# A change to a kernel

A Trainium2 kernel in raw Bass. Each change is traced through the code before it is run; then its result is given, and at the end why.

## The inputs

From the reference program:

~~~python
D_MODEL = 1024
BATCH = 1
SEQ = 256
DEPTH = 2
MLA_HEADS = 8
QK_NOPE = 64
QK_ROPE = 32
V_HEAD = 64
Q_LORA = 256
KV_LORA = 256
ROPE_THETA = 10000.0
ATTN_BLOCK = 128
SC_GROUPS = 8
SC_WIDTH = 512
SC_K = 3
CF_GROUPS = 8
CF_WIDTH = 512
CF_K = 31
GM_GROUPS = 4
GM_WIDTH = 512
GM_CHUNK = 128
N_BRANCH = 4
FFN_HIDDEN = -(-8 * D_MODEL // (3 * 256)) * 256
N_IN = Q_LORA + KV_LORA + QK_ROPE + 3 * SC_WIDTH + 2 * CF_WIDTH + 2 * GM_WIDTH + N_BRANCH * D_MODEL
EPS = 1e-6
CHUNK = 64
N_MEM = 256
NORM_EPS = 1e-6
NEG_INF = -1e30
RWKV_HEADS = 8
RWKV_HEAD_DIM = 64
RWKV_DIM = RWKV_HEADS * RWKV_HEAD_DIM
RWKV_DECAY_RANK = 64
RWKV_A_RANK = 64
RWKV_V_RANK = 32
RWKV_GATE_RANK = 128
RWKV_LNX_EPS = 1e-5 * RWKV_HEAD_DIM
RWKV_SIZES = (RWKV_DIM, RWKV_DIM, RWKV_DIM, RWKV_DECAY_RANK, RWKV_A_RANK, RWKV_GATE_RANK)
RWKV_COLS = sum(RWKV_SIZES)
DSA_HEADS = 8
DSA_HEAD_DIM = 64
DSA_DIM = DSA_HEADS * DSA_HEAD_DIM
IDX_HEADS = 8
IDX_DIM = 64
DSA_TOPK_MAX = 256
Q_BLOCK = 128
def setup_inputs(seed=0):
    out = dict(first_inputs(seed))
    for name, value in second_inputs(seed + 1).items():
        if name != "x":
            out[name + "_2"] = value
    return out
def setup_inputs(seed=0):
    import zlib
    import numpy as np
    out = dict(_drawn_inputs(seed))
    spreads = {}
    factors = {'mla_q_norm': 7.928,
     'mla_kv_norm': 5.704,
     'cf_conv_b': 2.674,
     'cf_ln_b': 4.345,
     'gm_ln_b': 3.812,
     'gm_bs': 5.0,
     'gate_b': 4.464,
     'norm_mix_2': 5.937,
     'rwkv_w2_2': 25.582,
     'rwkv_a0_2': 8.0,
     'rwkv_v0_2': 3.642,
     'rwkv_kk_2': 64.0,
     'rwkv_ka_2': 8.0,
     'rwkv_lnx_g_2': 64.0,
     'rwkv_lnx_b_2': 64.0,
     'dsa_q_norm_2': 55.007,
     'dsa_k_norm_2': 58.519,
     'idx_k_norm_2': 50.946,
     'norm_mem_2': 34.821,
     'mem_tok_norm_2': 31.7,
     'mem_q_norm_2': 33.262,
     'mem_k_norm_2': 33.202,
     'norm_ffn_2': 37.293,
     'moe_bias_2': 58.528,
     'rwkv_w0_2': 3.644}
    for name, (base, spread) in spreads.items():
        noise = np.random.default_rng([zlib.crc32(name.encode()), seed]).standard_normal(out[name].shape)
        drawn = base * np.exp(spread * noise) if base else spread * noise
        out[name] = jnp.asarray(drawn.astype(out[name].dtype))
    for name, factor in factors.items():
        out[name] = (out[name] * factor).astype(out[name].dtype)
    return out
~~~

## The kernel

This version passes the check below. Parts that the changes do not touch are left out, as marked.

~~~python
import numpy as np
from contextlib import ExitStack
import concourse.bass as bass
from concourse import mybir
S = 256
F32 = mybir.dt.float32
F32R = mybir.dt.float32r
I32 = mybir.dt.int32
U32 = mybir.dt.uint32
ALU = mybir.AluOpType
ACT = mybir.ActivationFunctionType
AXX = mybir.AxisListType.X
MUL, ADD, SUB, MAX, MIN = ALU.mult, ALU.add, ALU.subtract, ALU.max, ALU.min
# ... lines 14 to 24 left out
    off, at = {}, 0
    for l in range(2):
        for key, _, n in VECS1 + VECS2:
# ... lines 28 to 32 left out
    def __init__(self, kind):
        self.kind = kind
class Space:
    def __init__(self, v, i, free):
        self.v, self.i, self.free, self.out = v, i, free, "held"
class Ring:
    def __init__(self, views):
        self.views, self.now, self.i = views, [None] * len(views), 0
    def take(self):
        n = len(self.views)
        i = next(j % n for j in range(self.i, self.i + n) if self.now[j % n] is None or self.now[j % n].out != "held")
        self.i = (i + 1) % n
        self.now[i] = Space(self.views[i], i, self.now[i].out if self.now[i] else None)
        return self.now[i]
class Signals:
    def __init__(self, nc, ctx):
        self.nc, self.ctx, self.sem, self.count = nc, ctx, {}, {}
    def next(self, name, inc=1):
        if name not in self.sem:
            self.sem[name] = self.ctx.enter_context(self.nc.semaphore(name))
            self.count[name] = 0
        self.count[name] += inc
        return self.sem[name], self.count[name]
class Engine:
    def __init__(self, e, own):
        self.e, self.own, self.n, self.seen = e, own, 0, {}
    def wait_ge(self, *signals):
        for sem, value in flat(signals):
            if self.seen.get(sem.name, 0) < value:
                self.e.wait_ge(sem, value)
                self.seen[sem.name] = value
    def tick(self, ins):
        ins.then_inc(self.own)
        self.n += 1
        return self.own, self.n
# ... lines 68 to 75 left out
def weave(gens, weights, beside=iter(()), at=()):
    gens = [[g, w, 0.0] for g, w in zip(gens, weights)]
    at, turns = list(at), 0
    while gens:
        while at and at[0] <= turns:
            at.pop(0)
            next(beside, None)
        turns += 1
        gens.sort(key=lambda a: a[2])
        a = gens[0]
        try:
            a[2] += a[1] * (next(a[0]) or 1)
        except StopIteration:
            gens.pop(0)
    drive(beside)
# ... lines 91 to 97 left out
def together(*gens):
    gens = list(gens)
    while gens:
        for g in list(gens):
            try:
                next(g)
            except StopIteration:
                gens.remove(g)
        yield
def drive(g):
    for _ in g:
        pass
def finish(g):
    while True:
        try:
            next(g)
        except StopIteration as e:
            return e.value
# ... lines 116 to 126 left out
def build(nc, ctx, ins, out):
    P = Signals(nc, ctx)
# ... lines 129 to 131 left out
    SLOT, NRAW, NSPL, AHEAD, AHEAD_TILE = 1024, 4, 4, 2, 4
# ... lines 133 to 135 left out
    X = sb("X", 2048)
    HH = sb("HH", 2048, F32R)
    HL = sb("HL", 2048, F32R)
    VEC = sb("VEC", NVEC)
    CST = sb("CST", NCST)
    ROPE = sb("ROPE", 512)
    SC = sb("SC", 6 * 512)
    ST = sb("ST", 64)
    S8 = sb("S8", 32)
    RS = sb("RS", 4 * 48)
# ... lines 146 to 150 left out
    PS = [ctx.enter_context(nc.psum_tensor(f"ps{i}", [128, 512], F32)) for i in range(8)]
    Gb = Ring(PS[0:4])
    Ab = Ring(PS[4:8])
    Scr = Ring([SC[:, i * 512:(i + 1) * 512] for i in range(6)])
    Stat = Ring([ST[:, i * 4:(i + 1) * 4] for i in range(16)])
# ... lines 156 to 167 left out
    def pair(ap):
        return ap.rearrange("p (t s) -> p t s", s=S)
# ... lines 170 to 172 left out
    h2 = [pair(t[:, :]) for t in (HH, HL)]
    def vec(key, l, i=0, n=1):
        o = VO[key, l] + i
        return VEC[:, o:o + n]
    placed = [0]
    def big(off, *shape, dt=F32):
        n = int(np.prod(shape))
        assert off + n <= ARENA, (off, shape)
        placed[0] += 1
        v = nc.alloc_sbuf_tensor_at(f"b{placed[0]}_{off}", [128, n], dt, offset=arena_at + 4 * off)[:, :]
        if len(shape) == 1:
            return v
        if len(shape) == 2:
            return v.rearrange("p (a b) -> p a b", b=shape[1])
        if len(shape) == 3:
            return v.rearrange("p (a b c) -> p a b c", b=shape[1], c=shape[2])
        return v.rearrange("p (a b c d) -> p a b c d", b=shape[1], c=shape[2], d=shape[3])
# ... lines 190 to 194 left out
    def kcols(split):
        return lambda k: (split[0][:, k, :], split[1][:, k, :])
    def step(kind):
        st = Step(kind)
        steps.append(st)
        return st
    def bank(ring):
        b = ring.take()
        b.ps = b.v
        b.full = None
        return b
    def a_bank(full=True):
        b = bank(Ab)
        b.at = b.i + 4
        if full:
            b.full = P.next(f"ps{b.at}_full")
        return b
    def emptied(b):
        b.out = P.next(f"ps{b.at}_out")
        return b.out
    units, marks = [], [0]
    class Slots:
        def __init__(self, views):
            self.slots, self.i = [], -1
            self.more(views, None)
# ... lines 220 to 224 left out
        def take(self):
            self.i = (self.i + 1) % len(self.slots)
            return self.i, self.slots[self.i]
    def used_by(hi, lo, free):
        a = Step("use")
        a.hi, a.lo, a.free = hi, lo, free
# ... lines 231 to 234 left out
    def unit(arr, b0, m, k0, k1):
        return unit_of(arr[b0:b0 + m, :, k0 * 128:k1 * 128].rearrange("b p n -> p b n"), m, (k1 - k0) * 128)
    def unit_of(src, m, n, rows=None):
        u = Step("unit")
        u.i = len(units)
        u.src, u.m, u.n, u.rows, u.gains = src, m, n, rows, None
        f, raw = raws.take()
        _, split = splits.take()
        u.raw_after, u.split_after, raw.last, split.last = raw.last, split.last, u, u
# ... lines 244 to 246 left out
        u.free = None
        w = u.m * u.n
        u.buf = raw.v[:, 0:w]
        u.whi, u.wlo = [x[:, 0:w] for x in split.v]
# ... lines 251 to 256 left out
    def piece(u, col, t, k0, k1):
        p = Step("piece")
        p.u, p.col, p.t, p.k0, p.k1 = u, col, t, k0, k1
        p.mark = P.next("gemm")
        u.free = p.mark
        return p
    def gemm(kind, banks, kt, rhs, rdy, fields, ending=False, closing=False):
        wide = SLOT // (kt * 128) if kt <= 4 else 1
        for n, blocks in enumerate(banks):
# ... lines 266 to 287 left out
    def pairs(arr, b0, nb):
        return [[(arr, b) for b in range(i, min(i + 2, b0 + nb))] for i in range(b0, b0 + nb, 2)]
    def split(dst, src, rdy, fac=1.0):
        st = step("split")
        st.dst, st.src, st.rdy, st.fac = dst, src, rdy, fac
        st.hi, st.lo = P.next("sp_hi"), P.next("sp_lo")
        return [st.hi, st.lo]
    def sums(src, nt, fold=True):
        o = Step("sums")
        o.src, o.nt, o.bk, o.wait, o.end = src, nt, a_bank(full=False), [], None
# ... lines 298 to 300 left out
        st = step("sums")
        st.o, st.sq, st.first, st.last, st.us, st.rdy = o, sq, first, last, (0, 1), sq.done
        o.end = st.done = P.next("sums")
        sq.sc.out = st.done
    def sums_half(o, sq, u):
        st = step("sums")
        st.o, st.sq, st.first, st.last, st.us, st.rdy = o, sq, False, u == 1, (u,), sq.done
        o.end = st.done = sq.sc.out = P.next("sums")
    def fold_in(o, sq):
        st = step("fold")
        st.sc, st.sq, st.before = o.total.sc, sq, o.total.done
        st.done = sq.sc.out = P.next("fold")
        o.total = st
    def sums_pe(o, keep=0):
        while len(o.wait) > keep:
            sq = o.wait.pop(0)
# ... lines 317 to 327 left out
    def sums_pair(o, t0, rdy, keep=1):
        st = step("square")
        st.sc, st.src, st.t0, st.rdy = Scr.take(), o.src[:, t0:t0 + 2, :], t0, rdy
        st.done = P.next("square")
        o.wait.append(st)
        sums_pe(o, keep)
    def mean_rs(src, nt, scale, eps, rdy, final=1.0, o=None):
# ... lines 335 to 342 left out
        st = mean(o, scale, eps, final)
        yield
        return spread(st)
    def mean(o, scale, eps, final=1.0):
        st = step("mean")
        st.o, st.scale, st.eps, st.final, st.sc = o, scale, eps, final, Scr.take()
        emptied(o.bk)
        st.rs = P.next("rs")
        return st
    def spread(mn):
        st = step("spread")
        st.bk, st.sc, st.rdy = a_bank(), mn.sc, mn.rs
        mn.sc.out = st.bk.full
        return st.bk
    def head_rs(kind, src, nt, scale, eps, rdy, fields, heads=2, floor=None):
        w = heads
        bk = a_bank(full=False)
        for t0 in range(0, nt, 2):
            st = step("hsums")
            st.m, st.t0, st.w, st.bk, st.rdy = min(2, nt - t0), t0, w, bk, rdy
            st.sc, st.src = Scr.take(), src[:, t0:t0 + st.m, :]
            st.sq, st.done = P.next("square"), P.next("sums")
            st.sc.out = st.done
# ... lines 366 to 372 stand in the diff
        done = []
        for t0 in range(0, nt, 2):
            st = step(kind)
            st.m, st.t0, st.w, st.bk, st.sc, st.rdy, st.src = min(2, nt - t0), t0, w, a_bank(), hr.sc, hr.rs, src
            fields(st)
# ... lines 378 to 383 stand in the diff
        for t in range(0, nt, 2):
            st = step("scaled")
            st.src, st.t, st.gains, st.bk, st.sc, st.rdy = src, t, [vec(gkey, l, t + u) for u in range(2)], bk, Scr.take(), rdy
# ... lines 387 to 394 left out
    HEADS = [("nmp", 0, 0), ("nfp", 0, 13312), ("nmp", 1, 0), ("nfp", 1, 13312), ("nmix", 0, 27824),
# ... lines 396 to 403 left out
    def x_parts(p):
        if stage_no[0] >= len(HEADS):
            return None
        key, l, _ = HEADS[stage_no[0]]
        st = step("x_parts")
        st.p, st.gains = p, [vec(key, l, 2 * p + u) for u in range(2)]
        st.rdy = x_ready[p] if isinstance(x_ready[p], list) else [x_ready[p]] * 2
        st.dst = [d[:, 2 * p:2 * p + 2, :] for d in xg[0]]
        st.hi, st.lo = [P.next("xp_hi") for _ in range(2)], [P.next("xp_lo") for _ in range(2)]
# ... lines 413 to 415 left out
    def x_low(xp, us=(0, 1)):
        if xp is not None:
            st = step("x_low")
            st.xp, st.us = xp, us
    def x_squares(p):
        if p == 0:
# ... lines 422 to 444 stand in the diff
            for n, (b, us, pieces) in enumerate(self.jobs):
                st = step(self.kind + "_w")
                st.bk = b
                then.append(fields(n, st))
                if raw is not None:
                    raw_fields(st, raw)
                elif st.bk.out == "held":
                    emptied(st.bk)
                if n == ahead:
                    step("first_units").split_to = self.jobs[-1][1][-1].i + 1 + 2 * AHEAD
            while then:
                then = [g for g in [f() for f in then if f is not None] if g is not None]
    def raw_fields(st, raw):
        st.rsb = raw.rsb
# ... lines 459 to 461 left out
    def start(kind, banks, fields, parts, ahead=None):
        raw = Step("raw")
        raw.key, raw.l, _ = HEADS[stage_no[0]]
# ... lines 465 to 473 left out
        raw.rhs, raw.rdy = kcols(xg[0]), dict(xg_rdy)
        w = Wide(kind, banks, raw.rhs, raw.rdy)
        for k0, k1 in zip(parts, parts[1:]):
# ... lines 477 to 489 left out
        bk = spread(mn)
        st = step("rsb")
        st.bk, st.war = bk, list(rsb_read)
# ... lines 493 to 499 left out
    def gemm_late(kind, banks, rhs, rdy, fields):
        w = Wide(kind, banks[:2], rhs, rdy)
        w.part(0, 6)
        yield
        w.part(6, 8)
        w.take_out(fields, None)
        yield
        yield from gemm(kind, banks[2:], 8, rhs, rdy, lambda n, st: fields(n + 2, st), True)
# ... lines 508 to 513 left out
        toks, before = {}, None
# ... lines 515 to 532 left out
        bk = spread(mn)
        step("first_units").split_to = len(units) + 4
        sc = [Scr.take() for _ in range(4)]
        mul = []
        def scale(t0, n, last=False):
# ... lines 538 to 549 left out
        first = add()
# ... lines 551 to 570 left out
    def y_out(Y, key, l, war, ys, yd):
        last = []
        def f(n, st):
            sq = st.sq = Step("square")
# ... lines 575 to 594 left out
    def ld(queue, slot, dst, src, rdy=None):
        st = step("load")
        st.dst, st.src, st.rdy, st.queue = dst, src, rdy, queue
        st.done = P.next("ld_" + slot, 16)
        return st.done
    def take_up(dst, src, war=None):
# ... lines 601 to 603 left out
    def attention(nh, q, kk, scale, v, dst, dv, rdy, nks=(256, 256), pen=None):
        kept, turned, done = {}, {}, []
        for h in range(nh + 2):
            if h < nh:
# ... lines 608 to 620 left out
                kept[h] = st
                yield
            if h >= 2:
                g = h - 2
                tu = turned.pop(g)
                st = step("att_out")
                st.turn, st.nks, st.bk, st.v, st.dst, st.dv, st.g = tu, nks, a_bank(), v, dst(g), dv, g
                tu.sc.out = st.bk.full
                done.append(emptied(st.bk))
                yield
            if 1 <= h <= nh:
                g = h - 1
                s = kept.pop(g)
# ... lines 634 to 647 left out
    WM = [1.0, 1.4]
    def rope_tables(pos, freq, tables):
        first = step("rope_load")
        first.sc, first.sc2 = Scr.take(), Scr.take()
        first.pos, first.freq, first.ld = pos.partition_broadcast(128), freq, P.next("ld_pos", 16)
# ... lines 653 to 661 left out
        st = step("rope_sin")
        st.o, st.ang, st.done = table.o, table.ang, P.next("rope")
        return st.done
    rope = [None, []]
    def block1_mix(l):
# ... lines 667 to 670 left out
        QT = big(11264, 8, S)
        KT = big(13312, 8, S)
        V = big(15360, 2, 512)
        O = big(16384, 4, S)
# ... lines 675 to 686 left out
        zero.CA, zero.ZS, zero.rdy = CA, ZS, list(x_ready) if l else []
# ... lines 688 to 704 left out
        def normed():
            hd.update((yield from normed_x(raw)))
# ... lines 707 to 793 left out
        qd, vd, kd = [], [], []
# ... lines 795 to 926 left out
        M2 = big2(13312, 8, S)
        mt = {}
        for b, (src, key, W) in enumerate(((BcS, "s", "w_o_sc"), (GUS, "g", "w_o_gm"), (CYS, "y", "w_o_cf"), (CP2, "o", "w_o_mla"))):
# ... lines 930 to 965 left out
        for _ in rest_raw("up_gate", [[(Wg, j), (Wu, j)] for j in range(2, nt)], raw, to_f(2)):
# ... lines 967 to 986 left out
        for n, _ in enumerate(gemm("y_out", last_apart(pairs(ins["w_ffn_out"][l], 0, 8)), 22, kcols(F2), fd, y_out(Y, "nfo", l, None, ys, yd), True)):
# ... lines 988 to 993 left out
    def add_x(fac=1.0):
        def f(n, st):
            st.x, st.fac, st.before, st.plain = row(x3[:, 2 * n:2 * n + 2, :]), fac, None, False
            x_ready[n] = emptied(st.bk)
            after.append(n)
        return f
    after = []
    def added(g, keep=1):
        for _ in g:
            while after:
                p = after.pop(0)
                xp = x_parts(p)
                x_squares(p)
                x_low(xp)
                if p:
                    sums_pe(x_sums[0], keep)
            yield
    vf3 = big(21920, 4, S)
    mh, mem_k = {}, {"K": big(24224, 4, S)}
    mem_rs = {"row": ROPE[:, 0:S], "tokens": RS[:, 152:154]}
# ... lines 1014 to 1017 left out
        for t0 in range(0, 8, 2):
# ... lines 1019 to 1024 left out
        st = step("mem_rs")
        st.bk, st.mn = spread(mn), mn
        mn.sc.out = st.done = emptied(st.bk)
        st.tokens = P.next("mem_tokens")
        mn.sc.out = [st.done, st.tokens]
# ... lines 1030 to 1033 left out
        u.src, u.m, u.n, u.rows = ins["memT"][:, c * SLOT:(c + 1) * SLOT].rearrange("p (m n) -> p m n", m=1), 1, SLOT, None
        f, raw = raws.take()
        u.raw_after, raw.last, u.split_after = raw.last, u, used_by(None, None, after)
        u.raw, u.hi, u.lo, u.free = P.next(f"w_raw{f}", 16), P.next("w_hi"), P.next("w_lo"), None
# ... lines 1038 to 1042 left out
    def block2_mix(l):
# ... lines 1044 to 1046 left out
        CS = big(0, 15, S)
        CP = big(12032, 15, 257)
# ... lines 1049 to 1313 left out
        gates, od = [], []
        def sparse():
# ... lines 1316 to 1332 left out
            for rdy, sc, n, dst in tails:
                st = step("keys2_turn")
                st.rdy, st.sc, st.n, st.dst, st.bk = rdy, sc, n, dst, a_bank()
                sc.out = st.bk.full
                dd.append(emptied(st.bk))
# ... lines 1338 to 1344 stand in the diff
            for p in (2, 3, 4, 0, 1):
                st = step("rope2")
                st.dv, st.bk, st.sc, st.rdy, st.rope = DA[:, 2 * p:2 * p + 2, :], a_bank(), Scr.take(), [nd, dd], rope[1]
# ... lines 1348 to 1352 left out
            nks = (128, 256)
# ... lines 1354 to 1388 left out
        def beside():
            yield from gate_gemm()
            last = steps_of["gate2"].pieces[-1].mark
            us = [memory_unit(c, l, last) for c in range(2)]
# ... lines 1393 to 1397 left out
            kd = mem_k["done"] = []
# ... lines 1399 to 1406 left out
        M2 = big2(2048, 8, S)
        mt, done = {}, {}
# ... lines 1409 to 1428 left out
        def attended():
            yield from sparse()
            yield from until(lambda: "gfree" in kept)
            done["gfree"] = [kept["gfree"], kept["ends"]]
            done["osd"] = split(Os, O, [od, done["gfree"]])
            yield
# ... lines 1435 to 1452 stand in the diff
        def to_q(n, st):
            st.dst, st.war = Q[:, 2 * n:2 * n + 2, :], before
# ... lines 1455 to 1490 stand in the diff
        for _ in out:
            for p in list(after):
# ... lines 1493 to 1535 left out
    def router_parts(rdy):
        moe["rt"] = split(RTs, RT, moe["ld"])
        st = step("identity")
        st.IDR, st.TRI, st.TRIR, st.ONESR = IDR, TRI, TRIR, ONESR
        st.rdy, st.done = [rdy, moe["ld"]], P.next("moe_ident")
        moe["idr"] = st.done
        moe["lg"] = a_bank(full=False)
        moe["xt"] = []
# ... lines 1544 to 1753 left out
    t_vec = P.next("ld_vec", 16)
# ... lines 1755 to 1764 left out
    own = {e: ctx.enter_context(nc.semaphore(f"{e}_done")) for e in ("pe", "act", "dve", "pool", "sp")}
    def pe_program(e):
        E = Engine(e, own["pe"])
        def product(o, stat, mov, first, end):
            e.matmul(o, stat[0], mov[0], start=first, stop=False)
            e.matmul(o, stat[0], mov[1], start=False, stop=False)
            return e.matmul(o, stat[1], mov[0], start=False, stop=end)
        def mm(o, l, r, first=True, end=True):
            return e.matmul(o, l, r, start=first, stop=end)
        def turn(o, l):
            return e.transpose(o, l, IDENT[0:l.shape[0], 0:l.shape[0]])
        def gemm_step(st):
# ... lines 1777 to 1780 left out
            for p in st.pieces:
# ... lines 1782 to 1788 left out
                r.then_inc(p.mark[0])
        def wide(st):
            E.wait_ge(st.bk.free)
            for p in st.pieces:
                E.wait_ge(p.u.hi)
# ... lines 1794 to 1802 stand in the diff
            E.wait_ge(st.rdy)
            E.wait_ge(o.bk.free, t_cst)
            v = pair(sq.sc.v)
# ... lines 1806 to 1815 left out
        def hsums(st):
            E.wait_ge(st.sq)
# ... lines 1818 to 1839 left out
        def q_turn(st):
# ... lines 1841 to 1843 left out
        def values1(st):
# ... lines 1845 to 1856 left out
        def rows_of_weights(st):
# ... lines 1858 to 1869 left out
        def conv_mean(st):
# ... lines 1871 to 1875 left out
        def scores(st):
            E.wait_ge(st.rdy)
            E.wait_ge(st.bk.free)
            s3 = pair(st.bk.ps[:, :])
            for b in range(2):
                r = mm(s3[:, b, 0:st.nks[b]], st.q[:, b * 128:(b + 1) * 128], st.kk[:, 0:st.nks[b]])
            r.then_inc(st.bk.full[0])
        def att_turn(st):
            E.wait_ge(st.s.p)
            E.wait_ge(st.bk.free)
            tp = pair(st.bk.ps[:, :])
            for b in range(2):
                for kt in range(st.nks[b] // 128):
                    r = turn(tp[:, kt, b * 128:(b + 1) * 128], st.s.p3[:, b, kt * 128:(kt + 1) * 128])
            r.then_inc(st.bk.full[0])
        def att_out(st):
            E.wait_ge(st.turn.bk.out)
            E.wait_ge(st.bk.free)
            ps, p3, dv, g = st.bk.ps, pair(st.turn.sc.v), st.dv, st.g
            if st.nks[0] == 256:
                for kt in range(2):
                    r = mm(ps[0:dv, 0:S], st.v(g, kt), p3[:, kt, :], kt == 0, kt == 1)
# ... lines 1898 to 1940 left out
        def part(i):
            return slice(64 * i, 64 * i + 64)
# ... lines 1943 to 1951 left out
        def g_product(st):
            g = st.g
            keys = g.KTl if st.k else g.BT
# ... lines 1955 to 1958 left out
            for j in range(4):
                for x, b in enumerate(st.bks):
                    for c in range(2):
                        t0 = g.blk * 128 + 64 * c
# ... lines 1963 to 2146 left out
        def tile_down(st):
            for b in st.bks:
                E.wait_ge(b.free)
            for p in st.pieces:
                E.wait_ge(p.u.hi)
                E.wait_ge(p.u.lo)
                for k, at in p.k0:
                    for m, b in enumerate(st.bks):
                        E.wait_ge(st.t.ft[k][m])
                        first, end = k == 0, k == (10, 9)[st.half]
# ... lines 2157 to 2161 left out
                r.then_inc(p.mark[0])
        def scatter(st):
# ... lines 2164 to 2169 left out
                    for z in range(2):
                        r = mm(st.bk.ps[:, u * S:(u + 1) * S], st.DD[m][z][:, f], t.SELT[m], m + z == 0, m + z == t.n)
# ... lines 2172 to 2178 stand in the diff
                     gelu=gemm_step, gate1=gemm_step, gate2=gemm_step, merge=gemm_step, add_x=gemm_step, shift=gemm_step)
        for st in steps:
            if st.kind in table:
                table[st.kind](st)
    def act_program(e):
        E = Engine(e, own["act"])
        made = [0]
        def high_parts(upto):
            for u in units[made[0]:upto]:
# ... lines 2188 to 2190 left out
                if u.gains is None:
                    e.activation(u.whi, u.buf, ACT.Copy).then_inc(u.hi[0])
                    continue
                E.wait_ge(t_vec)
# ... lines 2195 to 2205 left out
        def square(st):
# ... lines 2207 to 2234 left out
        def hsums(st):
# ... lines 2236 to 2246 left out
        def q(st):
            E.wait_ge(st.bk.full)
            e.activation(st.QT[0:96, 2 * st.p:2 * st.p + 2, :], pair(st.bk.ps[0:96, :]), ACT.Copy).then_inc(st.bk.out[0])
        def values1(st):
            for tb, b in enumerate(st.bks):
                E.wait_ge(b.full)
                e.activation(st.V[:, tb, :], b.ps[:, :], ACT.Copy).then_inc(b.out[0])
        def values3_out(st):
            E.wait_ge(st.war, st.m)
            for tb, b in enumerate(st.bks):
                E.wait_ge(b.full)
                e.activation(st.V[:, tb, :], b.ps[:, :], ACT.Copy, scale=st.rs[:, tb:tb + 1]).then_inc(b.out[0])
        def mem_rs_row(st):
            E.wait_ge(st.bk.full)
            e.activation(mem_rs["row"], st.bk.ps[:, 0:S], ACT.Copy).then_inc(st.done[0])
        def scores(st):
            E.wait_ge(st.max)
            E.wait_ge(st.sc.free, st.su.free)
# ... lines 2265 to 2270 stand in the diff
            E.wait_ge(st.su.free)
            for b in range(2):
                p = st.p3[:, b, 0:st.nks[b]]
                ins = e.activation(p, p, ACT.Exp, bias=st.st.v[:, 2 + b:3 + b], accum_out=st.su.v[:, b:b + 1])
            ins.then_inc(st.exp[0])
        def att_turn(st):
# ... lines 2277 to 2280 left out
            else:
                tp, p3 = pair(st.bk.ps[:, :]), pair(st.sc.v)
                e.activation(p3[:, 0, :], tp[:, 0, :], ACT.Copy)
                e.activation(p3[:, 1, 128:256], tp[:, 1, 128:256], ACT.Copy).then_inc(st.bk.out[0])
        def conv_z(st):
            E.wait_ge(st.sc.free)
            E.wait_ge(st.z)
            e.activation(pair(st.sc.v), st.CY[:, 2 * st.p:2 * st.p + 2, :], ACT.Tanh, scale=0.5).then_inc(st.th[0])
        def gelu(st):
# ... lines 2290 to 2293 left out
        def gelu_end(st):
# ... lines 2295 to 2298 left out
        def gate1(st):
# ... lines 2300 to 2451 left out
        def tile_value(st):
            if st.t.parted:
# ... lines 2454 to 2456 left out
                e.activation(st.a.sums.v[0:64, 0:st.w], b.ps[64:128, 0:st.w], ACT.Copy).then_inc(st.side[0])
# ... lines 2458 to 2465 left out
        def tile_down(st):
            if st.ending:
                E.wait_ge(st.war)
                for m, b in enumerate(st.bks):
                    E.wait_ge(b.full)
# ... lines 2471 to 2477 stand in the diff
                     index=index, route=route)
        for st in steps:
# ... lines 2480 to 2483 left out
    def dve_program(e):
# ... lines 2485 to 2487 left out
        def low_parts(upto):
            for u in units[made[0]:upto]:
# ... lines 2490 to 2492 left out
                if u.gains is None:
                    e.tensor_tensor(u.wlo, u.buf, u.whi.bitcast(F32), SUB).then_inc(u.lo[0])
                    continue
                E.wait_ge(t_vec)
                for i, g in enumerate(u.gains):
                    part = slice(i * S, (i + 1) * S)
# ... lines 2499 to 2501 left out
        def tt(o, a, b, op):
            return e.tensor_tensor(o, a, b, op)
# ... lines 2504 to 2507 left out
        def stt(o, a, s, b, op0, op1):
            return e.scalar_tensor_tensor(out=o, in0=a, scalar=s, in1=b, op0=op0, op1=op1)
        def rsqrt(dst, src, scale, eps, w, done, final=1.0, floor=None, out=None):
# ... lines 2511 to 2537 left out
        def scaled_mean(src, scale, eps, w, done, root, final=1.0):
# ... lines 2539 to 2541 left out
            ts(v, src, float(scale * by), float(eps * by), MUL, ADD).then_inc(done[0])
# ... lines 2543 to 2550 left out
        def fold(st):
            E.wait_ge(st.before)
            E.wait_ge(st.sq.done)
            tt(st.sc.v, st.sc.v, st.sq.sc.v, ADD).then_inc(st.done[0])
        def mean(st):
# ... lines 2556 to 2558 left out
            scaled_mean(o.bk.ps[:, 0:2], st.scale, st.eps, 2, o.bk.out, st.rs, final=st.final)
# ... lines 2560 to 2566 stand in the diff
            E.wait_ge(st.bk.full)
            E.wait_ge(st.sc.free)
# ... lines 2569 to 2571 left out
        def x_low(st):
            xp = st.xp
            for u in st.us:
                E.wait_ge(xp.hi[u])
                stt(xp.dst[1][:, u, :], x3[:, 2 * xp.p + u, :], xp.gains[u], xp.dst[0][:, u, :].bitcast(F32), MUL, SUB).then_inc(xp.lo[u][0])
        def scaled_rsb(st):
            s3 = pair(st.sc.v)
            E.wait_ge(st.rdy, t_vec)
# ... lines 2580 to 2650 left out
        def conv_mean(st):
# ... lines 2652 to 2658 left out
        def conv_z(st):
# ... lines 2660 to 2672 left out
        def conv_y(st):
            z = st.a.CY[:, 2 * st.a.p:2 * st.a.p + 2, :]
            E.wait_ge(st.a.z, st.a.th)
            stt(z, pair(st.a.sc.v), 1.0, z, ADD, MUL).then_inc(st.done[0])
        def q_turn(st):
# ... lines 2678 to 2681 left out
            a = E.tick(tt(qr, qr, bc(COS[64:96, :], 2), MUL))
            tt(s3, pair(st.bk2.ps[64:96, :]), bc(SIN[64:96, :], 2), MUL).then_inc(st.bk2.out[0])
# ... lines 2684 to 2699 stand in the diff
            E.wait_ge(st.bk.full)
            a = [None, None]
# ... lines 2702 to 2714 left out
            E.wait_ge(st.exp)
            E.wait_ge(E.tick(e.reciprocal(su[:, 2:4], su[:, 0:2])))
# ... lines 2717 to 2719 left out
        def att_out(st):
            E.wait_ge(st.bk.full)
            e.tensor_copy(st.dst, st.bk.ps[0:st.dv, 0:S]).then_inc(st.bk.out[0])
        def times(st):
# ... lines 2724 to 2735 left out
        def gelu(st):
# ... lines 2737 to 2740 left out
        def gelu_end(st):
# ... lines 2742 to 2803 left out
        def shift(st):
            CP, CS, t0, m, pp = st.CP, st.CS, st.t0, st.m, st.pp
# ... lines 2806 to 2846 left out
        def kk(st):
# ... lines 2848 to 2850 left out
            ins.then_inc(st.done[0])
        def head_scaled(st):
# ... lines 2853 to 2859 stand in the diff
                ins = stt(st.src[:, st.t0 + u, :], st.src[:, st.t0 + u, :], st.gains[u], ps3[:, u, :], MUL, MUL)
            ins.then_inc(st.bk.out[0])
        by128 = "p t (b s) -> p t b s"
        def part(i):
            return slice(64 * i, 64 * i + 64)
        def rw_decay(st):
# ... lines 2866 to 2873 left out
        def rw_new_key(st):
# ... lines 2875 to 2908 left out
        def heads(ps, n=8):
# ... lines 2910 to 3154 left out
        table = dict(ranks=ranks, choose=choose, gather=gather, tile_gate=tile_gate, tile_value=tile_value, tile_turn=tile_turn,
                     tile_down=tile_down, scatter=add_x_step, identity=identity, mean_moe=mean_moe, ranking=ranking, gates=gates, place_gates=place_gates,
# ... lines 3157 to 3166 stand in the diff
        for st in steps:
            if st.kind in HAS_UNITS:
# ... lines 3169 to 3171 left out
    def pool_program(e):
        E = Engine(e, own["pool"])
        E.wait_ge(E.tick(e.memset(RS[:, 144:192], -0.5)))
        def mean(st):
            E.wait_ge(st.o.bk.out)
            e.tensor_tensor(st.sc.v[:, 2:4], RS[:, 0:2], RS[:, 144:146], ALU.pow).then_inc(st.rs[0])
        def mean_moe(st):
            E.wait_ge(st.o.bk.out)
            e.tensor_tensor(st.RSM, RS[:, 0:2], RS[:, 144:146], ALU.pow).then_inc(st.rs[0])
# ... lines 3181 to 3357 left out
~~~

## The check

Each version is built for the chip and then run in the instruction-level simulator with its race detector on. The run must end, and the outputs must be finite and agree with the reference within bounds. A version can fail by a data race, a semaphore race, a deadlock, NaN or inf, wrong values, a read of memory that it has not written, or a refusal by the build. The simulator fills memory that was never written with NaN and refuses most reads of bytes that still belong to an earlier tile.

## Change 1, to the kernel above

~~~diff
--- before.py
+++ after.py
@@ -366,7 +366,7 @@
             yield
         hr = step("hrs")
         hr.bk, hr.sums, hr.sc, hr.n = bk, st.done, Scr.take(), nt * 2 * w
-        hr.scale, hr.eps, hr.floor = scale, eps, floor
+        hr.scale, hr.eps, hr.floor, hr.final = scale, eps, floor, 1.0
         emptied(bk)
         hr.rs = P.next("rs")
         yield
@@ -378,6 +378,20 @@
             done.append(emptied(st.bk))
         hr.sc.out = st.bk.full
         return done
+    def head_roots(src, scale, eps, final, rdy, dst, war):
+        bk = a_bank(full=False)
+        for t0 in range(0, 4, 2):
+            st = step("hsums")
+            st.m, st.t0, st.w, st.bk, st.rdy = 2, t0, 1, bk, rdy[t0 // 2]
+            st.sc, st.src = Scr.take(), src[:, t0:t0 + 2, :]
+            st.sq, st.done = P.next("square"), P.next("sums")
+            st.sc.out = st.done
+        hr = step("hrs")
+        hr.bk, hr.sums, hr.sc, hr.n = bk, st.done, Space(dst, None, war), 8
+        hr.scale, hr.eps, hr.floor, hr.final = scale, eps, None, final
+        emptied(bk)
+        hr.rs = P.next("rs")
+        return hr.rs
     def rmsnorm(src, nt, gkey, l, dst, rdy, war=None, o=None):
         bk = yield from mean_rs(src, nt, 1.0 / (128 * nt), 1e-6, rdy, o=o)
         toks = {}
@@ -422,23 +436,28 @@
             x_sums[0] = sums(x3, 8)
         sums_pair(x_sums[0], 2 * p, x_ready[p], keep=4)
     class Wide:
-        def __init__(self, kind, banks, rhs, rdy):
-            self.kind, self.jobs = kind, []
+        def __init__(self, kind, banks, rhs, rdy, kt=8):
+            self.kind, self.jobs, self.kt = kind, [], kt
             self.rdy, self.rhs = rdy, rhs
             for blocks in banks:
                 b = bank(Gb)
                 b.at = b.i
-                us = [unit(arr, blk, 1, 0, 8) for arr, blk in blocks]
-                self.jobs.append((b, us, [piece(u, 0, t, 0, 8) for t, u in enumerate(us)]))
-                b.full = self.jobs[-1][2][-1].mark
+                if kt == 8:
+                    us = [unit(arr, blk, 1, 0, 8) for arr, blk in blocks]
+                    pieces = [piece(u, 0, t, 0, 8) for t, u in enumerate(us)]
+                else:
+                    us = [unit(*blocks[0], len(blocks), 0, kt)]
+                    pieces = [piece(us[0], t * kt * 128, t, 0, kt) for t in range(len(blocks))]
+                self.jobs.append((b, us, pieces))
+                b.full = pieces[-1].mark
         def part(self, k0, k1, job=None):
             for i, (b, us, pieces) in enumerate(self.jobs):
                 if job not in (None, i):
                     continue
                 st = step("wide")
-                st.bk, st.pieces, st.k0, st.k1, st.rhs, st.rdy = b, pieces, k0, k1, self.rhs, self.rdy
+                st.bk, st.pieces, st.k0, st.k1, st.rhs, st.rdy, st.kt = b, pieces, k0, k1, self.rhs, self.rdy, self.kt
                 st.split_to = us[-1].i + 1
-                if k1 == 8:
+                if k1 == self.kt:
                     st.split_to = self.jobs[-1][1][-1].i + 1 + min(i + 1, AHEAD)
         def take_out(self, fields, raw, ahead=None):
             then = []
@@ -1338,7 +1357,7 @@
             yield
             keys = ["dq"] * 4 + ["dk", "di"]
             def da_fields(st):
-                st.gains = [vec(keys[t], l) for t in range(st.t0, st.t0 + st.m)]
+                st.gains, st.gain = [vec(keys[t], l) for t in range(st.t0, st.t0 + st.m)], None
             nd = yield from head_rs("gain_norm", DA[:, 0:6, :], 6, 1.0 / 64, 1e-6, dd, da_fields)
             rp = []
             yield
@@ -1435,18 +1454,28 @@
             yield from until(lambda: len(gates) == 16)
             yield from paced(branch(True, 1, Os, "w_branch_b_2", done["osd"], done["gfree"]), W2B)
         weave([recurrence(), attended()], WT2, beside(), FILL2)
-        yield from added(gemm_late("add_x", pairs(ins["w_out_2"][l], 0, 8), kcols(M2), {k: mt[k // 2] for k in range(8)}, add_x(0.5)), 2)
-    def mem_norm(l, src, key, rdy):
-        def fields(st):
-            st.gains = [vec(key, l) for _ in range(st.m)]
-        return (yield from head_rs("gain_norm", src, 4, 1.0 / 128, 1e-6, rdy, fields, heads=1))
+        mg = step("mem_gain")
+        mg.dst, mg.src, mg.done = vec("mk", l), vec("mq", l), P.next("mem_gain")
+        def key_fields(st):
+            st.gains, st.gain = [mg.dst] * 2, mg.done
+        mem_k["norm"] = head_rs("gain_norm", mem_k["K"], 4, 1.0 / 128, 1e-6, mem_k["done"], key_fields, heads=1)
+        def out_products():
+            for n, _ in enumerate(gemm_late("add_x", pairs(ins["w_out_2"][l], 0, 8), kcols(M2), {k: mt[k // 2] for k in range(8)}, add_x(0.5))):
+                if n == 0:
+                    next(mem_k["norm"])
+                    next(mem_k["norm"])
+                if n == 1:
+                    next(mem_k["norm"])
+                yield
+        yield from added(out_products(), 2)
     def block2_mem(l):
         Q, K = big(6144, 4, S), mem_k["K"]
+        RQ = big(7168, 8)
         V = big(8192, 2, 512)
         O = big(9216, 4, S)
         Os = big2(10240, 4, S)
         mall = list(mh.values())
-        qd, vd, nd = [], [], []
+        qd, vd = [], []
         before = stage_end[0]
         if l:
             router_loads(before)
@@ -1455,36 +1484,77 @@
             qd.append(emptied(st.bk))
         start("copy_rs", pairs(ins["mem_wq_2"][l], 0, 4), to_q, ADDED)
         yield
+        kd = finish(mem_k["norm"])
         vals = Step("vals")
-        vals.bks, vals.full = [bank(Gb) for _ in range(2)], [None, None]
-        def values(g0, g1):
-            for g in range(g0, g1):
-                st = step("values3")
-                st.k0s, st.bks, st.rhs, st.rdy = [2 * g], vals.bks, kcols(h2), mall
-                u = unit(ins["w_mv"][l], g, 1, 0, 8)
-                st.pieces = [[piece(u, 0, tb, 0, 8) for tb in range(2)]]
-                st.split_to = u.i + 1 + AHEAD
-                for tb in range(2):
-                    vals.bks[tb].full = st.pieces[0][tb].mark
-                yield
-        def keys():
-            nd.append((yield from mem_norm(l, K, "mk", mem_k["done"])))
-        def queries():
-            nd.append((yield from mem_norm(l, Q, "mq", qd)))
-        weave([together(keys(), queries()), values(0, 4)], WM)
-        st = step("values3_out")
-        st.bks, st.V, st.war = vals.bks, V, before
-        for b in st.bks:
-            b.at = b.i
-            vd.append(emptied(b))
-        st.rs, st.m = mem_rs["tokens"], mem_rs["done"]
-        if l:
-            router_parts(before)
+        vals.bks = [bank(Gb) for _ in range(2)]
+        def values(g):
+            st = step("values3")
+            st.k0s, st.bks, st.rhs, st.rdy = [2 * g], vals.bks, kcols(h2), mall
+            u = unit(ins["w_mv"][l], g, 1, 0, 8)
+            st.pieces = [[piece(u, 0, tb, 0, 8) for tb in range(2)]]
+            st.split_to = u.i + 1 + AHEAD
+            for tb in range(2):
+                vals.bks[tb].full = st.pieces[0][tb].mark
+        def values_out():
+            st = step("values3_out")
+            st.bks, st.V, st.war = vals.bks, V, before
+            for b in st.bks:
+                b.at = b.i
+                vd.append(emptied(b))
+            st.rs, st.m = mem_rs["tokens"], mem_rs["done"]
+            if l:
+                router_parts(before)
+        kept, turned, od = {}, {}, []
+        def scores(h):
+            st = kept[h] = step("scores_rs")
+            st.q, st.kk, st.nks, st.rdy, st.rq, st.rs = Q[:, h, :], K[:, h, :], (256, 256), [kd, qd], RQ[:, 2 * h:2 * h + 2], roots
+            st.bk, st.sc, st.st, st.su = a_bank(), Scr.take(), Stat.take(), Stat.take()
+            st.p3 = pair(st.sc.v)
+            st.max, st.exp = P.next("att_max"), emptied(st.bk)
+            st.p = P.next("att_p")
+            st.st.out, st.su.out = st.exp, st.p
+        def turn(h):
+            s = kept.pop(h)
+            st = turned[h] = step("att_turn")
+            st.s, st.nks, st.bk, st.sc = s, s.nks, a_bank(), Scr.take()
+            s.sc.out = st.bk.full
+            emptied(st.bk)
+        def summed(h):
+            st = step("att_out")
+            st.turn, st.nks, st.bk, st.v, st.dst, st.dv, st.g = turned.pop(h), (256, 256), a_bank(), lambda g, kt: V[:, kt, g * 128:(g + 1) * 128], O[:, h, :], 128, h
+            st.turn.sc.out = st.bk.full
+            od.append(emptied(st.bk))
+        values(0)
+        roots = head_roots(Q, 1.0 / 128, 1e-6, 128 ** -0.5, qd, RQ, before)
+        scores(0)
+        scores(1)
+        values(1)
+        values(2)
+        turn(0)
+        scores(2)
+        values(3)
+        values_out()
         yield
-        od = yield from attention(4, lambda h: Q[:, h, :], lambda h: K[:, h, :], 128 ** -0.5, lambda h, kt: V[:, kt, h * 128:(h + 1) * 128],
-                                  lambda h: O[:, h, :], 128, [nd, vd])
-        os = [split([x[:, 2 * n:2 * n + 2, :] for x in Os], O[:, 2 * n:2 * n + 2, :], od[2 * n:2 * n + 2]) for n in range(2)]
-        out = gemm("add_x", pairs(ins["mem_wo_2"][l], 0, 8), 4, kcols(Os), {k: os[k // 2] for k in range(4)}, add_x(), True, bool(l))
+        turn(1)
+        scores(3)
+        summed(0)
+        turn(2)
+        summed(1)
+        os = [split([x[:, 0:2, :] for x in Os], O[:, 0:2, :], od[0:2])]
+        turn(3)
+        banks = pairs(ins["mem_wo_2"][l], 0, 8)
+        rdy = {0: os[0], 1: os[0]}
+        first = Wide("add_x", banks[0:2], kcols(Os), rdy, 4)
+        first.part(0, 2)
+        summed(2)
+        summed(3)
+        rdy[2] = rdy[3] = split([x[:, 2:4, :] for x in Os], O[:, 2:4, :], od[2:4])
+        def products():
+            first.part(2, 4)
+            first.take_out(add_x(), None)
+            yield
+            yield from gemm("add_x", banks[2:], 4, kcols(Os), rdy, lambda n, st: add_x()(n + 2, st), True, bool(l))
+        out = products()
         if not l:
             yield from added(out)
             return
@@ -1794,9 +1864,9 @@
                 E.wait_ge(p.u.lo)
                 for k in range(st.k0, st.k1):
                     E.wait_ge(st.rdy[k])
-                    c = slice(k * 128, (k + 1) * 128)
-                    r = product(st.bk.ps[:, p.t * S:(p.t + 1) * S], (p.u.whi[:, c], p.u.wlo[:, c]), st.rhs(k), k + p.t == 0, k == 7 and p is st.pieces[-1])
-                if st.k1 == 8:
+                    c = slice(p.col + k * 128, p.col + (k + 1) * 128)
+                    r = product(st.bk.ps[:, p.t * S:(p.t + 1) * S], (p.u.whi[:, c], p.u.wlo[:, c]), st.rhs(k), k + p.t == 0, k + 1 == st.kt and p is st.pieces[-1])
+                if st.k1 == st.kt:
                     r.then_inc(p.mark[0])
         def sums_step(st):
             o, sq = st.o, st.sq
@@ -2172,7 +2242,7 @@
             r.then_inc(st.bk.full[0])
         table = dict(xt_turn=xt_turn, ranks=ranks, pick=pick, gather=gather, tile_gate=tile_up, tile_value=tile_up, tile_turn=tile_turn,
                      tile_down=tile_down, scatter=scatter, wide=wide, copy_rs=gemm_step, up_gate=gemm_step, shift_rs=gemm_step, y_out=gemm_step, sums=sums_step, spread=spread, hsums=hsums, kk_norm=hspread, y_norm=hspread, gain_norm=hspread, kr_rope=kr_rope, q=gemm_step, q_turn=q_turn,
-                     values1=values1, values2=rows_of_weights, values3=rows_of_weights, conv_mean=conv_mean, scores=scores, scores_pen=scores, att_turn=att_turn,
+                     values1=values1, values2=rows_of_weights, values3=rows_of_weights, conv_mean=conv_mean, scores=scores, scores_rs=scores, scores_pen=scores, att_turn=att_turn,
                      att_out=att_out, gm_mix=gm_mix, decay=decay, v_low=v_low, v_mix=v_mix, rw_bonus=rw_bonus, g_turn=g_turn, g_product=g_product, g_low=g_low, g_w=g_w,
                      g_double=g_double, g_merge_z=g_merge_z, g_merge=g_merge, g_solve=g_solve, g_out=g_out, g_state=g_state, state=state, y_state=y_state, y_center=y_center,
                      keys2=gemm_step, keys2_turn=keys2_turn, rope2=rope2, index=index, logits=logits, copy=gemm_step, mem_key=gemm_step, glu=gemm_step, times=gemm_step,
@@ -2265,6 +2335,13 @@
             for b in range(2):
                 ins = e.activation(st.p3[:, b, :], pair(st.bk.ps[:, :])[:, b, :], ACT.Exp, bias=st.st.v[:, 2 + b:3 + b],
                                    scale=float(st.scale), accum_out=st.su.v[:, b:b + 1])
+            ins.then_inc(st.exp[0])
+        def scores_rs(st):
+            E.wait_ge(st.max)
+            E.wait_ge(st.sc.free, st.su.free, st.rs)
+            for b in range(2):
+                ins = e.activation(st.p3[:, b, :], pair(st.bk.ps[:, :])[:, b, :], ACT.Exp, bias=st.st.v[:, 2 + b:3 + b],
+                                   scale=st.rq[:, b:b + 1], accum_out=st.su.v[:, b:b + 1])
             ins.then_inc(st.exp[0])
         def scores_pen(st):
             E.wait_ge(st.max)
@@ -2471,7 +2548,7 @@
                     e.activation(st.DD[m][0], b.ps[:, :], ACT.Copy).then_inc(st.hi[m][0])
         table = dict(xt_turn=xt_turn, pick=pick, gather=gather, tile_gate=tile_gate, tile_value=tile_value, tile_turn=tile_turn, tile_down=tile_down,
                      load=load, split=split_step, square=square, x_parts=x_parts, rsb=rsb, v_first=v_first, y_out=y_out, y_out_w=y_out, up_gate=up_gate, up_gate_w=up_gate, hsums=hsums, copy=copy, glu=glu, q=q, values1=values1, values3_out=values3_out, mem_rs=mem_rs_row,
-                     scores=scores, scores_pen=scores_pen, att_turn=att_turn, conv_z=conv_z, gelu=gelu, gm_gelu=gelu, gelu_end=gelu_end, gate1=gate1,
+                     scores=scores, scores_rs=scores_rs, scores_pen=scores_pen, att_turn=att_turn, conv_z=conv_z, gelu=gelu, gm_gelu=gelu, gelu_end=gelu_end, gate1=gate1,
                      gate2=gate2, rope_load=rope_load, rope_sin=rope_sin, shift=shift, rw_low=rw_low, decay=decay, v_low=v_low, v_mix=v_mix,
                      rw_decay=rw_decay, rw_new_key=rw_new_key, rw_receptance=rw_receptance, rw_keys=rw_keys, g_turn=g_turn, g_w=g_w,
                      g_double=g_double, g_merge_z=g_merge_z, g_solve=g_solve, g_out=g_out, g_state=g_state, keys2=keys2, keys2_turn=keys2_turn,
@@ -2560,7 +2637,7 @@
         def hrs(st):
             E.wait_ge(st.sc.free)
             E.wait_ge(st.sums)
-            rsqrt(st.sc.v[:, 0:st.n], st.bk.ps[:, 0:st.n], st.scale, st.eps, st.n, st.rs, floor=st.floor, out=st.bk.out)
+            rsqrt(st.sc.v[:, 0:st.n], st.bk.ps[:, 0:st.n], st.scale, st.eps, st.n, st.rs, final=st.final, floor=st.floor, out=st.bk.out)
         def scaled(st):
             s3 = pair(st.sc.v)
             E.wait_ge(st.rdy, t_vec)
@@ -2684,16 +2761,26 @@
             E.wait_ge(a, st.bk2.out)
             tt(qr, qr, s3, ADD).then_inc(st.done[0])
         def scores(st):
-            s, su = st.st.v, st.su.v
+            s = st.st.v
             E.wait_ge(st.st.free)
             E.wait_ge(st.bk.full)
             E.wait_ge(E.tick(e.reduce_max(s[:, 0:2], pair(st.bk.ps[:, :]), AXX)))
             ts(s[:, 2:4], s[:, 0:2], -float(st.scale), None, MUL).then_inc(st.max[0])
+            normed(st)
+        def normed(st):
+            su = st.su.v
             E.wait_ge(st.exp)
             E.wait_ge(E.tick(e.reciprocal(su[:, 2:4], su[:, 0:2])))
             for b in range(2):
                 ins = ts(st.p3[:, b, :], st.p3[:, b, :], su[:, 2 + b:3 + b], None, MUL)
             ins.then_inc(st.p[0])
+        def scores_rs(st):
+            s = st.st.v
+            E.wait_ge(st.st.free)
+            E.wait_ge(st.bk.full)
+            E.wait_ge(E.tick(e.reduce_max(s[:, 0:2], pair(st.bk.ps[:, :]), AXX)), st.rs)
+            stt(s[:, 2:4], s[:, 0:2], -1.0, st.rq, MUL, MUL).then_inc(st.max[0])
+            normed(st)
         def scores_pen(st):
             s, su, p3, nks = st.st.v, st.su.v, st.p3, st.nks
             E.wait_ge(st.rdy, st.sc.free)
@@ -2853,7 +2940,11 @@
             o = st.src[:, st.t0:st.t0 + st.m, :]
             E.wait_ge(st.bk.full)
             tt(o, o, pair(st.bk.ps[:, 0:st.m * S]), MUL).then_inc(st.bk.out[0])
+        def mem_gain(st):
+            E.wait_ge(t_vec)
+            tt(st.dst, st.dst, st.src, MUL).then_inc(st.done[0])
         def gain_norm(st):
+            E.wait_ge(st.gain)
             E.wait_ge(st.bk.full)
             ps3 = pair(st.bk.ps[:, 0:st.m * S])
             for u in range(st.m):
@@ -3157,10 +3248,10 @@
                      split=split_step, x_low=x_low, scaled_rsb=scaled_rsb, copy_rs=copy_rs, copy_rs_w=copy_rs, shift_rs=shift_rs, shift_rs_w=shift_rs,
                      up_gate=up_gate, up_gate_w=up_gate, up_rs=up_rs,
                      mem_key=mem_key, mem_rs=mem_tokens, fold=fold, mean=mean, hrs=hrs, scaled=scaled, res_scale=res_scale, residual=residual, kr_rope=kr_rope, glu=glu, conv=conv,
-                     conv_mean=conv_mean, conv_z=conv_z, conv_y=conv_y, q_turn=q_turn, scores=scores, scores_pen=scores_pen, att_out=att_out, times=times,
+                     conv_mean=conv_mean, conv_z=conv_z, conv_y=conv_y, q_turn=q_turn, scores=scores, scores_rs=scores_rs, scores_pen=scores_pen, att_out=att_out, times=times,
                      short=short, gelu=gelu, gm_gelu=gelu, gelu_end=gelu_end, gm_stats=gm_stats, gm_root=gm_root, gm_norm=gm_norm, gm_mix=gm_mix, half_bias=half_bias, merge=merge, add_x=add_x_step, add_x_w=add_x_step,
                      rope_table=rope_table, shift=shift, rw_low=rw_low, decay=decay, cumsum=cumsum, v_low=v_low, v_mix=v_mix,
-                     kk=kk, kk_norm=head_scaled, y_norm=head_scaled, gain_norm=gain_norm, rw_decay=rw_decay, rw_new_key=rw_new_key,
+                     mem_gain=mem_gain, kk=kk, kk_norm=head_scaled, y_norm=head_scaled, gain_norm=gain_norm, rw_decay=rw_decay, rw_new_key=rw_new_key,
                      rw_receptance=rw_receptance, rw_keys=rw_keys, rw_keys_end=rw_keys_end, rw_bonus=rw_bonus, g_product=g_product, g_low=g_low,
                      g_diag=g_diag, g_double=g_double, g_merge=g_merge, g_state=g_state, g_out=g_out, state=state, y_state=y_state, y_center=y_center,
                      y_gate=y_gate, rope2=rope2, index=index, index_mask=index_mask, top8=top8, penalty=penalty, route=route)
~~~

### Trace

1. Hunks in order.
   - `hr.final = 1.0` is added in `head_rs`.
   - New `head_roots`: one Ab bank, two `hsums`, one `hrs` writing to `dst` (8 columns).
   - `Wide` gains `kt`, with one two-block unit per job when `kt` is 4.
   - `da_fields` sets `gain` to None.
   - `mem_gain` multiplies VEC column mk by mq in place. The key norm moves into the `w_out_2` product as generator `mem_k["norm"]`.
   - `block2_mem`: new RQ at 7168 (8 columns). The `attention` call is replaced by hand-placed `scores`, `turn`, `summed`, `values` and `values_out`. The output product's first two banks are split in halves of k.
   - PE `wide` uses `p.col` and `st.kt`. ACT and DVE gain `scores_rs`, DVE gains `normed` and `mem_gain`, `gain_norm` waits `st.gain`, and the tables get the new names.

2. Generator counts for `mem_k["norm"]`. `head_rs` yields after each of the two `hsums` (t0 = 0, 2) and once after `hrs`. Two `next` calls at n == 0 emit both `hsums`, the third at n == 1 emits `hrs`, and `finish` emits the two `gain_norm` steps and returns `done`. Is the Ab bank held too long? It is taken at n == 0 and emptied at n == 1, before `added` takes the `x_sums` bank. The scratch `hr.sc` stays held until `finish`, and `Ring.take` skips held slots. With the few squares held under `keep=2`, six slots suffice as far as the printed lines show. Closed.

3. Is VEC's mk column ready for `gain_norm`? `mem_gain` waits `t_vec`, writes on DVE and increments `mem_gain` to 1 (layer 0) or 2 (layer 1). `E.wait_ge(st.gain)` precedes the read. The Trainium skill (VectorE page) says same-engine order does not make a read-after-write safe, and this wait supplies the order. For `da_fields` the gain is None, the same value an unused ring slot's `free` passes to `wait_ge`. Closed.

4. `Wide` with kt = 4. `unit(arr, b, 2, 0, 4)` has n = 512, m = 2, so 1024 elements, equal to SLOT. Pieces sit at columns 0 and 512. In `wide`, t = 1, k = 3 gives columns 512 + 384 to 1024, in range. `start` is true only for k + p.t == 0, so the bank's bits are cleared once and piece 1 overwrites on clear bits, as the skill's PSUM page allows for disjoint columns. `stop` comes at k = 3 of the last piece. The four `gemm` marks are drawn at construction. No other piece is created before `part(2, 4)` increments them in order. `rdy` is one dict, filled for 2 and 3 before the engine programs run. Closed.

5. Mathematics of `scores_rs`. K carries mk·mq, and RQ holds the query root times 128^-0.5 through `final`. `stt(s[:, 2:4], s[:, 0:2], -1.0, st.rq, MUL, MUL)` gives -max·rq, and a positive root keeps the maximum a maximum. ACT takes `scale=st.rq[:, b:b + 1]`, a legal [128,1] pointer operand. The DVE wait covers both the reduce and `st.rs`, and ACT waits `st.rs` too. The column order inside the `hsums` bank and the body of `rsqrt` are left out, so no finding there.

6. RQ space: Q covers 6144 to 7168, RQ 7168 to 7176, V starts at 8192, and `hrs` waits `before` through `st.sc.free`. Printed lines show no overlap.

7. Scratch in the hand-placed sequence. After scores 0 and 1, two are held. `turn(0)` peaks at 3 and leaves 2, scores 2 makes 3, `turn(1)` peaks at 4 and leaves 3, scores 3 makes 4. `summed(0)` leaves 3, and `turn(2)` peaks at 4. Never above six. Closed.

8. The removed call was `attention(..., [nd, vd])`. `vd` holds the `ps_out` marks of `values3_out`, the instructions that write V. The new `scores` has `st.rdy = [kd, qd]`. Apart from where it is created, `vd` now appears only in `vd.append(emptied(b))`. Who then orders V's writes before PE reads them? The reader is `att_out`:
   `E.wait_ge(st.turn.bk.out)`, `E.wait_ge(st.bk.free)`, then `mm(ps[0:dv, 0:S], st.v(g, kt), ...)`. Neither wait names V, so any order must come indirectly.

9. ACT order around the write: turn 0 copy, scores 2 exp, the `values3_out` copies (`st.V[:, tb, :]`, tb = 0, 1), turn 1 copy, scores 3 exp. PE order after the last values product: turn 1, scores 3, `summed(0)`, turn 2, `summed(1)`. An indirect order needs PE to have waited on something at or after the V copies by the time it reaches `summed(0)`.

10. Bank walk for layer 0, with `head_roots` on Ab bank r: scores 0 on r+1, scores 1 on r+2, turn 0 on r+3, scores 2 on r, turn 1 on r+1, scores 3 on r+2, `summed(0)` on r+3. Waits on PE:
    - turn 1: `st.s.p` of scores 1 (DVE, needing exp 1), and bank r+1 free at exp 0.
    - scores 3: `kd`, `qd`, and bank r+2 free at exp 1.
    - `summed(0)`: turn 0's `bk.out`, and bank r+3 free at that same increment.
    All of these precede `values3_out` on ACT. The PE values product for g = 3 is an input of the V copies, which orders PE before ACT and not the reverse.

11. Does layer 1 close it? `router_parts` takes a bank there and holds it, moving turn 1 to r+2, scores 3 to r+3 and `summed(0)` to r. The last is free at exp 2, still earlier on ACT than the V copies. The same hole remains.

12. Is `summed(1)` covered? It waits for turn 1's ACT copy, issued after the V copies. The skill calls ACT a strict FIFO, so that head is far better placed. The hole is head 0's read of `V[:, kt, 0:128]` for kt = 0 and 1, against the ACT writes of the same bytes.

13. Is it harmless in timing? After the last values product, PE has only four transposes and two score products before head 0. ACT must finish exp 2 and two 512-column copies out of PSUM. Nothing forces the copies to finish first. A read that comes early would take old or unwritten bytes, but the missing order exists on every schedule, which is what a race detector looks for.

14. Other places. `od[0:2]` is sliced after two appends and `od[2:4]` after four. `after` may hold two entries at the first yield, and both consumers loop over it. Semaphore `rs`: the root's `hrs` depends on Q, which depends on the preceding mean's root, so its increments stay ordered. The first two close on printed lines; the third rests partly on lines left out.

15. Weighing: one fault stands, certain on every schedule. PE reads V for head 0 with no wait, direct or indirect, on the ACT copies that write it, because `vd` lost its only reader. Wrong values or NaN would be consequences of the same gap, met later than the detector's report. The forecast is a data race on V.

Verdict before the run: it fails with a data race (chance of passing: 5 in 100).

### Result

The version read memory that it had not written, or went out of bounds.

~~~text
RuntimeError: Attempt to read data for sbuf tensor b176_8192_224 (id: 206) accessed memory that's potentially conflicting with
  - b163_7936_211 (line 182, 
~~~

## Trying a fix

Steps 8 to 13 found it. `b176_8192_224` is `V`, from `big(8192, 2, 512)`; PE reads it while bytes still belong to `b163_7936_211`, whose line is cut off. `vd` must precede head 0; a snapshot in `scores(h)` reaches only `scores(3)`, whereas live `vd` would deadlock `scores(0)`.

~~~diff
--- before.py
+++ after.py
@@ -1508,5 +1508,5 @@
         def scores(h):
             st = kept[h] = step("scores_rs")
-            st.q, st.kk, st.nks, st.rdy, st.rq, st.rs = Q[:, h, :], K[:, h, :], (256, 256), [kd, qd], RQ[:, 2 * h:2 * h + 2], roots
+            st.q, st.kk, st.nks, st.rdy, st.rq, st.rs = Q[:, h, :], K[:, h, :], (256, 256), [kd, qd, list(vd)], RQ[:, 2 * h:2 * h + 2], roots
             st.bk, st.sc, st.st, st.su = a_bank(), Scr.take(), Stat.take(), Stat.take()
             st.p3 = pair(st.sc.v)
~~~

`vd` is empty for heads 0 to 2 and holds both marks at `scores(3)`, which PE runs before every `summed`. ACT reaches `values3_out` through earlier steps only, so the wait closes no cycle, and later increments of those bank marks follow it. No space is added. The left-out body of `rsqrt` and the column order of RQ could still hide a second fault, but a pass is likelier. Chance of passing: 80 in 100.

The patched version passed the check.

The run confirms that PE's missing order on `values3_out` caused the refused read; the patched version was not run on a chip. The try said that the line of `b163_7936_211` is cut off, but the message gives it: line 182, the `nc.alloc_sbuf_tensor_at` call in `big`. Only what follows the number is missing. The patch cures the fault at its source. It gives up a little: head 3's score products, which do not use V, now also wait for both V copies. The left-out body of `rsqrt` and the RQ column order hid nothing that the check reports. The printed lines show no other place to mend.

## Why change 1 failed

The deciding rule is the check's own: it refuses most reads of bytes that still belong to an earlier tile, this one included. Before the change, `attention` received `[nd, vd]`, which protected V, likely through the scores' readiness on left-out lines.

A chip would be exposed too: the Trainium skill's architecture overview says engines run in parallel and synchronize only through semaphores, so PE could multiply stale bytes. That is not run.

The trace in hindsight. Steps 8 to 10 found the missing order on V, and recounting the banks and ACT positions confirms them. The wrong step is 15: "Wrong values or NaN would be consequences of the same gap, met later than the detector's report." It assumed that the race detector speaks first and never weighed the ownership check as a class of its own.

Step 13 had already written that an early read "would take old or unwritten bytes", and had counted only four transposes and two score products on PE against an exp and two 512-column copies on ACT. `big` makes a fresh view at offset 8192 for V. Together with the ownership rule, these favoured a read of unwritten memory over a data race.

Step 11 claims "The same hole remains" for layer 1, and `router_parts` is printed in full. The one bank it holds was counted, so that claim stands. The message names no layer, but the missing order in layer 0 stands without that claim, and the patched version's wait covers both layers.

To carry over. When a hand-scheduled sequence replaces a helper call, check that each readiness list passed to the helper still has a reader. If the unordered access is a consumer that can overtake the first write of a newly placed view, weigh the unwritten or earlier-tile read before the data race.
